# A change to a kernel

A Trainium2 kernel in Tile. Each change is traced through the code before it is run; then its result is given, and at the end why.

## The inputs

From the reference program:

~~~python
D_MODEL = 1024
BATCH = 1
SEQ = 512
DEPTH = 2
MIX_WIDTH = D_MODEL
POOL_WIDTH = MIX_WIDTH // 4
POOL_WINDOWS = (2, 4, 8, 16)
POOL_GROUPS = len(POOL_WINDOWS)
POOL_GROUP_DIM = POOL_WIDTH // POOL_GROUPS
HEAD_DIM = 64
ATTN_WIDTH = MIX_WIDTH - POOL_WIDTH
N_HEADS = ATTN_WIDTH // HEAD_DIM
DILATED_PATTERNS = ((128, 1), (512, 4), (2048, 16))
ROPE_THETA = 500000.0
ROPE_DIM = HEAD_DIM // 4
D_FF = 2816
IN_PROJ_WIDTH = POOL_WIDTH + 3 * ATTN_WIDTH
NORM_EPS = 1e-6
MASK_VALUE = -1e30
kernel_name = "hybrid_pool_dilated_attn_macaron_encoder"
_drawn_inputs = setup_inputs
def setup_inputs(seed: int = 0) -> dict:
    key = jax.random.key(seed)
    ks = jax.random.split(key, 20)
    f32 = jnp.float32
    def normal(k, shape, fan_in):
        return jax.random.normal(k, shape, f32) * (fan_in ** -0.5)
    def gain(k, shape):
        return jnp.ones(shape, f32) + 0.02 * jax.random.normal(k, shape, f32)
    x = jax.random.normal(ks[0], (BATCH, SEQ, D_MODEL), f32)
    start = jax.random.randint(ks[1], (BATCH, 1), 0, 4096, dtype=jnp.int32)
    positions = start + jnp.arange(SEQ, dtype=jnp.int32)[None, :]
    return {
        "x": x,
        "positions": positions,
        "ffn1_norm": gain(ks[2], (DEPTH, D_MODEL)),
        "ffn1_w_gate": normal(ks[3], (DEPTH, D_MODEL, D_FF), D_MODEL),
        "ffn1_w_up": normal(ks[4], (DEPTH, D_MODEL, D_FF), D_MODEL),
        "ffn1_w_down": normal(ks[5], (DEPTH, D_FF, D_MODEL), D_FF),
        "mix_norm": gain(ks[6], (DEPTH, D_MODEL)),
        "w_in": normal(ks[7], (DEPTH, D_MODEL, IN_PROJ_WIDTH), D_MODEL),
        "pool_w": normal(ks[8], (DEPTH, POOL_GROUPS, POOL_GROUP_DIM, POOL_GROUP_DIM), POOL_GROUP_DIM),
        "pool_scale": gain(ks[9], (DEPTH, POOL_WIDTH)),
        "w_out": normal(ks[10], (DEPTH, MIX_WIDTH, D_MODEL), MIX_WIDTH),
        "ffn2_norm": gain(ks[11], (DEPTH, D_MODEL)),
        "ffn2_w_gate": normal(ks[12], (DEPTH, D_MODEL, D_FF), D_MODEL),
        "ffn2_w_up": normal(ks[13], (DEPTH, D_MODEL, D_FF), D_MODEL),
        "ffn2_w_down": normal(ks[14], (DEPTH, D_FF, D_MODEL), D_FF),
        "final_norm": gain(ks[15], (D_MODEL,)),
    }
def setup_inputs(seed=0):
    import zlib
    import numpy as np
    out = dict(_drawn_inputs(seed))
    spreads = {}
    factors = {'ffn1_norm': 4.724,
     'mix_norm': 4.619,
     'pool_scale': 5.179,
     'ffn2_norm': 5.742,
     'final_norm': 2.864}
    for name, (base, spread) in spreads.items():
        noise = np.random.default_rng([zlib.crc32(name.encode()), seed]).standard_normal(out[name].shape)
        drawn = base * np.exp(spread * noise) if base else spread * noise
        out[name] = __import__('jax').numpy.asarray(drawn.astype(out[name].dtype))
    for name, factor in factors.items():
        out[name] = (out[name] * factor).astype(out[name].dtype)
    return out
~~~

## The kernel

This version passes the check below.

~~~python
import math
from contextlib import ExitStack
import numpy as np
import concourse.bass as bass
import concourse.tile as tile
from concourse import mybir
from concourse._compat import with_exitstack
F32 = mybir.dt.float32
F32R = mybir.dt.float32r
I32 = mybir.dt.int32
AF = mybir.ActivationFunctionType
ALU = mybir.AluOpType
P = 128
S = 512
D = 1024
DEPTH = 2
KD = D // P
FF = 2816
NF = FF // P
HD = 64
NH = 12
NPAIR = NH // 2
AW = NH * HD
PW = 256
EPS = 1e-6
BIG = -1.0e30
PATTERNS = ((128, 1), (512, 4), (2048, 16))
POOL_WINDOWS = (2, 4, 8, 16)
INV_FREQ = [1.0, 0.1939227432012558, 0.03760603070259094, 0.007292664609849453,
            0.0014142135623842478, 0.00027424818836152554, 5.3182957344688475e-05,
            1.0313385246263351e-05]
GW = S + 3 * P
FG = (((0, 6), (6, 11)), ((11, 17), (17, 22)))
TWO_PI = 2.0 * math.pi
C1 = 6.28125
C2 = float(np.float32(np.int32(round((TWO_PI - C1) * 2.0**21)) / 2.0**21))
C3 = TWO_PI - C1 - C2
MAGIC = 1.5 * 2.0**23
SWAP = [(i + 8 if i < 8 else i - 8 if i < 16 else i) for i in range(32)]
def shape_constants():
    p = np.arange(P)
    x = np.arange(GW)
    delta = np.abs(p[:, None] + 3 * P - x[None, :])
    count = np.zeros(delta.shape, np.int64)
    for window, dil in PATTERNS:
        count += (delta <= window // 2) & (delta % dil == 0)
    bias = np.full(delta.shape, BIG, np.float64)
    bias[count > 0] = 8.0 * np.log(count[count > 0])
    pos = np.arange(S)
    icnt = np.zeros((P, 2, S), np.float32)
    for g, w in enumerate(POOL_WINDOWS):
        lo = np.maximum(pos - w // 2, 0)
        hi = np.minimum(pos + w - 1 - w // 2, S - 1)
        icnt[(g % 2) * 64:(g % 2) * 64 + 64, g // 2, :] = 1.0 / (hi - lo + 1)
    col = np.zeros((P, 2), np.float32)
    for r in range(P):
        d = r % HD
        if d < 16:
            col[r, 0] = INV_FREQ[d % 8]
            col[r, 1] = -1.0 if d < 8 else 1.0
    return bias.astype(np.float32), icnt, col, np.eye(P, dtype=np.float32)
@with_exitstack
def trunk(ctx: ExitStack, tc: tile.TileContext, a: dict):
    nc = tc.nc
    const = ctx.enter_context(tc.tile_pool(name="const", bufs=1))
    sb = ctx.enter_context(tc.tile_pool(name="sb", bufs=1))
    psum = ctx.enter_context(tc.tile_pool(name="psum", bufs=1, space=bass.MemoryType.PSUM))
    NW, NT = 24, 28
    def t4(shape, dt, name):
        return sb.tile(shape, dt, tag="t4", name=name, bufs=NW)
    def t2(shape, dt, name):
        return sb.tile(shape, dt, tag="t2", name=name, bufs=NT)
    def t3(shape, dt, name):
        return sb.tile(shape, dt, tag="t3", name=name, bufs=8)
    def bank(tag, name):
        return psum.tile([P, S], F32, tag=tag, name=name, bufs=2)
    x = [const.tile([P, S], F32, name=f"x{c}") for c in range(KD)]
    vecs = const.tile([P, a["vecs"].shape[1]], F32, name="vecs")
    ident = const.tile([P, P], F32, name="ident")
    col = const.tile([P, 2], F32, name="col")
    gbias = const.tile([P, GW], F32, name="gbias")
    ones = const.tile([P, 1], F32, name="ones")
    npow = const.tile([P, 4], F32, name="npow")
    cosT = const.tile([P, S], F32, name="cosT")
    sinT = const.tile([P, S], F32, name="sinT")
    def gain(n, c):
        return vecs[:, n * KD + c:n * KD + c + 1]
    def pscale(l, c):
        o = (3 * DEPTH + 1) * KD + 2 * l + c
        return vecs[:, o:o + 1]
    def startup(norm):
        nc.scalar.dma_start(x[0], a["xT"][0])
        load()
        nc.gpsimd.dma_start(vecs, a["vecs"])
        for c in range(1, KD):
            (nc.scalar if c % 2 else nc.sync).dma_start(x[c], a["xT"][c])
        nc.vector.memset(ones, 1.0 / D)
        nc.vector.memset(npow, -0.5)
        norm.scaled(0)
        divide()
        flush()
        for c in range(1, KD):
            norm.scaled(c)
    def tables():
        nc.gpsimd.dma_start(ident, a["ident"])
        nc.gpsimd.dma_start(col, a["col"])
        nc.gpsimd.dma_start(gbias, a["bias"])
        pi = t2([P, S], I32, "pos_i")
        pos = a["positions"]
        nc.gpsimd.dma_start(pi, bass.AP(tensor=pos.tensor, offset=pos.offset, ap=[[0, P], [1, S]]))
        ang = t2([P, S], F32, "ang")
        k = t2([P, S], F32, "kmul")
        nc.vector.tensor_copy(ang, pi)
        nc.vector.tensor_scalar(ang, ang, col[:, 0:1], None, op0=ALU.mult)
        nc.vector.tensor_scalar(k, ang, 1.0 / TWO_PI, MAGIC, op0=ALU.mult, op1=ALU.add)
        nc.vector.tensor_scalar(k, k, MAGIC, None, op0=ALU.subtract)
        for c in (C1, C2, C3):
            nc.vector.scalar_tensor_tensor(ang, k, -c, ang, op0=ALU.mult, op1=ALU.add)
        pif = float(np.float32(3.1415925))
        nc.vector.tensor_scalar(ang, ang, pif, -pif, op0=ALU.min, op1=ALU.max)
        nc.scalar.activation(sinT, ang, AF.Sin)
        nc.scalar.activation(k, ang, AF.Sin, scale=0.5)
        nc.vector.tensor_tensor(k, k, k, op=ALU.mult)
        nc.vector.tensor_scalar(cosT, k, -2.0, 1.0, op0=ALU.mult, op1=ALU.add)
        nc.vector.tensor_scalar(sinT, sinT, col[:, 1:2], None, op0=ALU.mult)
    order = []
    for l in range(DEPTH):
        def ffn_units(i):
            gu = [(("g", i, l, f, s), a[f"gu{i}"][l, f, s], D, t4) for f in range(NF) for s in range(2)]
            dn = [[(("d", i, l, d, f0), a[f"dn{i}"][l, d, :, f0 * P:f1 * P], (f1 - f0) * P, t3)
                   for d in range(KD) for f0, f1 in part] for part in FG]
            n = NF + 2
            return gu[:n] + dn[0] + gu[n:] + dn[1]
        vu = [[(("v", l, hf, g), a["wv"][l, hf, g], 768, t4) for g in range(4)] for hf in range(2)]
        qk = [(("qk", l, p_, s), a["wqk"][l, p_, s], D, t4) for p_ in range(NPAIR) for s in range(2)]
        pu = [(("p", l, c), a["wp"][l, c], D, t4) for c in range(2)]
        wo = [(("o", l, d), a["wo"][l, d], D, t4) for d in range(KD)]
        order += ffn_units(1) + vu[0] + qk[:2] + vu[1] + pu[:1] + qk[2:] + pu[1:] + wo + ffn_units(2)
    raws, parts = [], []
    later = []
    def flush():
        todo = later[:]
        del later[:]
        for f in todo:
            f()
    AHEAD_RAW, AHEAD = 3, 2
    def load():
        key, src, n, mk = order[len(raws)]
        raw = mk([P, n], F32, f"raw{len(raws)}")
        nc.sync.dma_start(raw, src)
        raws.append(raw)
    def divide():
        i = len(parts)
        key, src, n, mk = order[i]
        hi = mk([P, n], F32R, f"whi{i}")
        nc.scalar.activation(hi, raws[i], AF.Copy)
        lo = mk([P, n], F32R, f"wlo{i}")
        raw = raws[i]
        later.append(lambda: nc.vector.tensor_tensor(lo, raw, hi.bitcast(F32), op=ALU.subtract))
        raws[i] = None
        parts.append((hi, lo))
    taken = [0]
    deferring = [False]
    def take(*key):
        i = taken[0]
        assert order[i][0] == key, (order[i][0], key)
        taken[0] += 1
        while len(parts) < min(i + AHEAD + 1, len(order)):
            while len(raws) < min(len(parts) + AHEAD_RAW, len(order)):
                load()
            divide()
            if not deferring[0]:
                flush()
        w, parts[i] = parts[i], None
        return w
    def mm3(ps, w, o, act, start, stop):
        hi, lo = w
        nc.tensor.matmul(ps, hi[:, o:o + P], act[0], start=start, stop=False)
        nc.tensor.matmul(ps, hi[:, o:o + P], act[1], start=False, stop=False)
        nc.tensor.matmul(ps, lo[:, o:o + P], act[0], start=False, stop=stop)
    def planes(t):
        return t[:, 0, :], t[:, 1, :]
    def split(dst, src, scale=None):
        hi, lo = dst
        if scale is None:
            nc.scalar.activation(hi, src, AF.Copy)
            nc.vector.tensor_tensor(lo, src, hi.bitcast(F32), op=ALU.subtract)
        else:
            nc.scalar.activation(hi, src, AF.Copy, scale=scale)
            nc.vector.scalar_tensor_tensor(lo, src, scale, hi.bitcast(F32), op0=ALU.mult, op1=ALU.subtract)
    def split_later(dst, src, then=None):
        hi, lo = dst
        nc.scalar.activation(hi, src, AF.Copy)
        def rest():
            nc.vector.tensor_tensor(lo, src, hi.bitcast(F32), op=ALU.subtract)
            if then is not None:
                then()
        later.append(rest)
    class Norm:
        def __init__(self, n, name):
            self.n, self.name, self.h, self.acc = n, name, [], None
        def scaled(self, c):
            h = planes(t4([P, 2, S], F32R, f"h_{self.name}_{c}"))
            split(h, x[c], gain(self.n, c))
            self.h.append(h)
        def chunk(self, c):
            if self.n is not None:
                self.scaled(c)
            self.square(c)
        def square(self, c):
            sq = t2([P, S], F32, f"sq_{self.name}_{c}")
            nc.scalar.activation(sq, x[c], AF.Square)
            if c == 0:
                self.acc = sq
            else:
                nc.vector.tensor_tensor(self.acc, self.acc, sq, op=ALU.add)
        def finish_col(self):
            nm = self.name
            ms = bank("D", f"ms_{nm}")
            for t in range(4):
                nc.tensor.matmul(ms[:, t:t + 1], self.acc[:, t * P:(t + 1) * P], ones,
                                 start=True, stop=True)
            r = const.tile([P, 4], F32, tag="rcol", name=f"rcol_{nm}", bufs=2)
            nc.vector.tensor_scalar(r, ms[:, 0:4], EPS, None, op0=ALU.add)
            nc.gpsimd.tensor_tensor(r, r, npow, op=ALU.pow)
            self.col = r
        def finish_row(self):
            nm = self.name
            rb = bank("D", f"rb_{nm}")
            for t in range(4):
                nc.tensor.transpose(rb[:, t * P:(t + 1) * P], self.col[:, t:t + 1].to_broadcast([P, P]), ident)
            rs = const.tile([P, S], F32, tag="rstd", name=f"rstd_{nm}", bufs=1)
            nc.vector.tensor_copy(rs, rb)
            self.row = rs
    rot = [0]
    def nextbank(name):
        t = "ABC"[rot[0] % 3]
        rot[0] += 1
        return bank(t, name)
    def ffn(which, l, norm, nxt, first=False):
        nm = f"f{which}{l}"
        acts = [None] * NF
        def gate_up(f):
            pg = nextbank(f"pg_{nm}_{f}")
            wg = take("g", which, l, f, 0)
            for k in range(KD):
                mm3(pg, wg, k * P, norm.h[k], k == 0, k == KD - 1)
            if f == 0 and first:
                for c in range(KD):
                    norm.square(c)
            if f == 0 and not first:
                norm.finish_col()
            pu = nextbank(f"pu_{nm}_{f}")
            wu = take("g", which, l, f, 1)
            for k in range(KD):
                mm3(pu, wu, k * P, norm.h[k], k == 0, k == KD - 1)
            if f == 0 and first:
                norm.finish_col()
            if f == 0:
                norm.finish_row()
            g = t2([P, S], F32, f"gs_{nm}_{f}")
            u = t2([P, S], F32, f"us_{nm}_{f}")
            nc.vector.tensor_tensor(g, pg, norm.row, op=ALU.mult)
            nc.scalar.activation(g, g, AF.Silu)
            nc.vector.tensor_tensor(u, pu, norm.row, op=ALU.mult)
            nc.vector.tensor_tensor(u, u, g, op=ALU.mult)
            act = (t2([P, S], F32R, f"ah_{nm}_{f}"), t2([P, S], F32R, f"al_{nm}_{f}"))
            split(act, u)
            acts[f] = act
        def down(d, groups):
            f_first, f_last = groups[0][0], groups[-1][1] - 1
            ps = nextbank(f"pd_{nm}_{d}_{f_first}")
            for (f0, f1) in groups:
                w = take("d", which, l, d, f0)
                for f in range(f0, f1):
                    mm3(ps, w, (f - f0) * P, acts[f], f == f_first, f == f_last)
            nc.vector.scalar_tensor_tensor(x[d], ps, 0.5, x[d], op0=ALU.mult, op1=ALU.add)
        for f in range(NF // 2 + 1):
            gate_up(f)
        for d in range(KD):
            down(d, FG[0])
        for f in range(NF // 2 + 1, NF):
            gate_up(f)
        for d in range(KD):
            down(d, FG[1])
            nxt.chunk(d)
    def mix(l, norm, nxt):
        nm = f"m{l}"
        rc = const.tile([P, S], F32, tag="rc", name=f"rc_{nm}")
        rsn = const.tile([P, S], F32, tag="rsn", name=f"rsn_{nm}")
        h = norm.h
        kk, qq, vv = {}, {}, {}
        y = [None] * KD
        yh = [None] * KD
        def values(half):
            tags = "AABB"
            ps = [bank(tags[t], f"pv_{nm}_{half}_{t}") for t in range(4)]
            for g in range(4):
                hi, lo = take("v", l, half, g)
                for t in range(4):
                    for k in (2 * g, 2 * g + 1):
                        o = (k % 2) * 384
                        for n, (p_, q_) in enumerate(((0, hi), (0, lo), (1, hi))):
                            nc.tensor.matmul(ps[t][:, :384], h[k][p_][:, t * P:(t + 1) * P], q_[:, o:o + 384],
                                             start=(k == 0 and n == 0), stop=(k == KD - 1 and n == 2))
                if g < 3:
                    yield
            if half == 0:
                norm.finish_col()
            for t in range(4):
                yield "tail"
                v = t3([P, 6, 2, HD], F32R, f"v_{nm}_{half}_{t}")
                src = ps[t][:, :384].rearrange("p (h d) -> p h d", d=HD)
                rcol = norm.col[:, t:t + 1]
                nc.scalar.activation(v[:, :, 0, :], src, AF.Copy, scale=rcol)
                nc.vector.scalar_tensor_tensor(v[:, :, 1, :], src, rcol, v[:, :, 0, :].bitcast(F32),
                                               op0=ALU.mult, op1=ALU.subtract)
                vv[half, t] = v
        def project(w, ps):
            for k in range(KD):
                mm3(ps, w, k * P, h[k], k == 0, k == KD - 1)
                if k % 2 and k < KD - 1:
                    yield
        def qk(pr, s, before=None, tag="A"):
            name = f"{'qk'[s]}_{nm}_{pr}"
            ps = bank(tag, f"pp_{name}")
            yield from project(take("qk", l, pr, s), ps)
            if before is not None:
                before()
                yield "tail"
            t = t2([P, S], F32, f"ra_{name}")
            sh = t2([P, S], F32, f"rb_{name}")
            nc.vector.tensor_tensor(t, ps, rc, op=ALU.mult)
            nc.vector.stream_shuffle(sh, ps, SWAP)
            nc.gpsimd.tensor_tensor(sh, sh, rsn, op=ALU.mult)
            nc.gpsimd.tensor_tensor(t, t, sh, op=ALU.add)
            hl = t4([P, 2, S], F32R, f"hl_{name}")
            yield "tail"
            yield
            def stacks():
                for j in range(2):
                    hd = 2 * pr + j
                    src = hl[j * HD:(j + 1) * HD].bitcast(F32)
                    if s == 0:
                        st = t4([P, 2, S], F32R, f"qq_{nm}_{hd}")
                        nc.sync.dma_start(st[0:HD].bitcast(F32), src)
                        nc.sync.dma_start(st[HD:P].bitcast(F32), src)
                        qq[hd] = st
                    else:
                        st = t2([P, S], F32R, f"kk_{nm}_{hd}")
                        nc.sync.dma_start(st[0:HD].bitcast(F32), src[:, 0, :])
                        nc.sync.dma_start(st[HD:P].bitcast(F32), src[:, 1, :])
                        kk[hd] = st
            split_later(planes(hl), t, stacks)
        den, nmx, ex, pp, po, rden = {}, {}, {}, {}, {}, {}
        def scores(hd, it):
            name = f"{nm}_{hd}"
            if it == 0:
                den[hd] = const.tile([P, 4], F32, tag="den", name=f"den_{name}", bufs=3)
                nmx[hd] = const.tile([P, 4], F32, tag="nmx", name=f"nmx_{name}", bufs=3)
                ex[hd] = []
            ps = bank("B", f"ps_{name}_{it}")
            for z in range(2):
                nc.tensor.matmul(ps, qq[hd][:, z, it * P:(it + 1) * P], kk[hd], start=(z == 0), stop=(z == 1))
            e = t2([P, S], F32, f"e_{name}_{it}")
            o = (3 - it) * P
            nc.vector.tensor_tensor_reduce(e, ps, gbias[:, o:o + S], -0.125, 3.0e38,
                                           ALU.add, ALU.min, nmx[hd][:, it:it + 1])
            nc.scalar.activation(e, e, AF.Exp, bias=nmx[hd][:, it:it + 1], scale=-1.0,
                                 accum_out=den[hd][:, it:it + 1])
            ex[hd].append(e)
        def weigh(hd, jt):
            name = f"{nm}_{hd}"
            pt = bank("C", f"pt_{name}_{jt}")
            for it in range(4):
                nc.tensor.transpose(pt[:, it * P:(it + 1) * P], ex[hd][it][:, jt * P:(jt + 1) * P], ident)
            t = (t2([P, S], F32R, f"ph_{name}_{jt}"), t2([P, S], F32R, f"pl_{name}_{jt}"))
            split_later(t, pt)
            pp[hd, jt] = t
            if jt == 3:
                pr, j = divmod(hd, 2)
                if j == 0:
                    rden[pr] = t2([P, 4, 2, HD], F32, f"rden_{nm}_{pr}")
                r = const.tile([P, 4], F32, tag="rd", name=f"rd_{name}", bufs=2)
                nc.vector.reciprocal(r, den[hd])
                nc.vector.tensor_copy(rden[pr][:, :, j, :], r.unsqueeze(2).to_broadcast([P, 4, HD]))
        def gather(hd, jt):
            if jt == 0:
                po[hd] = bank("D", f"po_{nm}_{hd}")
            v, (ph, pl) = vv[hd // 6, jt], pp.pop((hd, jt))
            wide = lambda: nc.tensor.matmul(po[hd], v[:, hd % 6].rearrange("p z d -> p (z d)"), ph,
                                            start=(jt == 0), stop=(jt == 3))
            if jt < 3:
                wide()
            nc.tensor.matmul(po[hd][0:HD], v[:, hd % 6, 0, :], pl, start=False, stop=False)
            if jt == 3:
                wide()
                combine(hd)
        def combine(hd):
            pr, j = divmod(hd, 2)
            name = f"{nm}_{hd}"
            if j == 0:
                y[2 + pr] = t2([P, S], F32, f"y_{nm}_{pr}")
            y0 = y[2 + pr]
            tl = t2([P, S], F32, f"tl_{name}")
            nc.scalar.activation(tl[0:HD], po[hd][HD:P], AF.Copy)
            later.append(lambda: nc.vector.tensor_tensor(y0[j * HD:(j + 1) * HD], po[hd][0:HD], tl[0:HD],
                                                         op=ALU.add))
        def normalise(pr):
            rd = bank("D", f"rdt_{nm}_{pr}")
            for it in range(4):
                nc.tensor.transpose(rd[:, it * P:(it + 1) * P], rden[pr][:, it].rearrange("p j d -> p (j d)"), ident)
            later.append(lambda: nc.vector.tensor_tensor(y[2 + pr], y[2 + pr], rd, op=ALU.mult))
        def prepare(c):
            yh[c] = planes(t4([P, 2, S], F32R, f"yh_{nm}_{c}"))
            split_later(yh[c], y[c])
        def pool(c, tag="A"):
            name = f"pool_{nm}_{c}"
            ps = bank(tag, f"pp_{name}")
            yield from project(take("p", l, c), ps)
            W = S + 16
            v = t4([P, W], F32, f"v_{name}")
            nc.gpsimd.memset(v[:, 0:8], 0.0)
            nc.gpsimd.memset(v[:, S + 8:W], 0.0)
            nc.vector.tensor_tensor(v[:, 8:S + 8], ps, norm.row, op=ALU.mult)
            ic = t2([P, S], F32, f"ic_{name}")
            nc.sync.dma_start(ic, a["icnt"][:, c])
            raw = t2([P, P], F32, f"pwr_{name}")
            nc.gpsimd.memset(raw, 0.0)
            for g in range(2):
                nc.sync.dma_start(raw[g * 64:(g + 1) * 64, g * 64:(g + 1) * 64], a["pool_w"][l, 2 * c + g])
            s = t4([P, W], F32, f"s_{name}")
            r = t4([P, W], F32, f"r_{name}")
            add = lambda o, i, sh, lo, n: nc.gpsimd.tensor_tensor(
                o[:, lo:lo + n], i[:, lo - sh[0]:lo - sh[0] + n], i[:, lo + sh[1]:lo + sh[1] + n], op=ALU.add)
            add(s, v, (1, 0), 1, W - 1)
            if c == 0:
                add(r, s, (1, 1), 8, S)
                first, second = s, r
            else:
                add(r, s, (1, 1), 2, W - 3)
                add(s, r, (2, 2), 4, W - 7)
                add(r, s, (4, 4), 8, S)
                first, second = s, r
            yield "tail"
            yield
            yield
            m = t2([P, S], F32, f"m_{name}")
            nc.vector.tensor_tensor(m[0:64], first[0:64, 8:S + 8], ic[0:64], op=ALU.mult)
            nc.vector.tensor_tensor(m[64:P], second[64:P, 8:S + 8], ic[64:P], op=ALU.mult)
            nc.vector.tensor_tensor(m, m, v[:, 8:S + 8], op=ALU.subtract)
            pw = (t2([P, P], F32R, f"pwh_{name}"), t2([P, P], F32R, f"pwl_{name}"))
            split_later(pw, raw)
            yield
            d = (t2([P, S], F32R, f"dh_{name}"), t2([P, S], F32R, f"dl_{name}"))
            split_later(d, m)
            yield
            yield
            po_ = bank("D", f"po_{name}")
            mm3(po_, pw, 0, d, True, True)
            yc = t2([P, S], F32, f"y_{name}")
            nc.scalar.activation(yc, po_, AF.Copy, scale=pscale(l, c))
            y[c] = yc
        wo, pso = {}, {}
        def out(d, ks):
            if d not in wo:
                wo[d] = take("o", l, d)
                pso[d] = bank("AABBC"[d], f"po_{nm}_{d}") if d < 5 else nextbank(f"po_{nm}_{d}")
            for k in ks:
                mm3(pso[d], wo[d], k * P, yh[k], k == 0, k == 7)
        def residual(d):
            nc.vector.tensor_tensor(x[d], pso[d], x[d], op=ALU.add)
            nxt.chunk(d)
        live = []
        def advance():
            said = []
            for g in list(live):
                said.append(next(g, "end"))
                if said[-1] == "end":
                    live.remove(g)
            return said
        def run(gen):
            live.append(gen)
            while True:
                flush()
                if advance()[-1] is not None:
                    break
        def scaled_tables():
            norm.finish_row()
            nc.vector.tensor_tensor(rc, cosT, norm.row, op=ALU.mult)
            nc.vector.tensor_tensor(rsn, sinT, norm.row, op=ALU.mult)
        deferring[0] = True
        run(values(0))
        run(qk(0, 0, before=scaled_tables, tag="C"))
        run(qk(0, 1, tag="C"))
        run(values(1))
        run(pool(0, tag="C"))
        run(qk(1, 0, tag="C"))
        fill = [qk(1, 1)]
        for p_ in range(2, NPAIR):
            fill += [qk(p_, 0), qk(p_, 1)]
        fill += [pool(1)]
        plan = {(9, 1): (0,), (9, 2): (2,), (9, 3): (3,), (10, 0): (4,), (10, 2): (5,), (11, 2): (1,), (12, 2): (6,)}
        work = {(10, 0): ((0, (0, 2)),), (10, 1): ((1, (0, 2)),), (10, 2): ((0, (3, 4)),), (10, 3): ((1, (3, 4)),),
                (11, 0): ((0, (5,)),), (11, 1): ((1, (5,)),), (11, 3): ((0, (1,)), (1, (1,))),
                (12, 0): ((2, (0, 2, 3)),), (12, 1): ((2, (4, 5, 1)),),
                (12, 2): ((3, (0, 2, 3)),), (12, 3): ((3, (4, 5, 1)),)}
        for s in range(NH + 1):
            if s < len(fill):
                live.append(fill[s])
            for q in range(4):
                if s < NH:
                    scores(s, q)
                flush()
                if q < 2 and s > 1:
                    gather(s - 2, q + 2)
                if q == 0 and s >= 4 and s % 2 == 0:
                    normalise((s - 4) // 2)
                for c in plan.get((s, q), ()):
                    prepare(c)
                for d, ks in work.get((s, q), ()):
                    out(d, ks)
                advance()
                if s > 0:
                    weigh(s - 1, q)
                    if q > 1:
                        gather(s - 1, q - 2)
        assert not live
        flush()
        gather(NH - 1, 2)
        out(0, (6,))
        out(1, (6,))
        gather(NH - 1, 3)
        flush()
        normalise(NPAIR - 1)
        flush()
        prepare(7)
        flush()
        out(2, (6,))
        out(3, (6,))
        out(4, (0, 2, 3, 4, 5, 1, 6))
        deferring[0] = False
        flush()
        for d in range(5):
            out(d, (7,))
            residual(d)
        for d in range(5, KD):
            out(d, (0, 2, 3, 4, 5, 1, 6, 7))
            residual(d)
    norms = [[Norm(3 * l + i, f"n{l}{i}") for i in range(3)] for l in range(DEPTH)]
    last = Norm(None, "nf")
    with tc.manual_schedule():
        startup(norms[0][0])
        tables()
        for l in range(DEPTH):
            n1, n2, n3 = norms[l]
            ffn(1, l, n1, n2, l == 0)
            mix(l, n2, n3)
            ffn(2, l, n3, norms[l + 1][0] if l + 1 < DEPTH else last)
        last.finish_col()
        last.finish_row()
        for c in range(KD):
            nc.vector.scalar_tensor_tensor(x[c], x[c], gain(3 * DEPTH, c), last.row, op0=ALU.mult, op1=ALU.mult)
            nc.sync.dma_start(a["out"][c], x[c])
def kernel(**inputs):
    import concourse.bacc as bacc
    from concourse.bass_utils import run_bass_kernel_spmd
    v = {k: np.asarray(t) for k, t in inputs.items()}
    L = DEPTH
    arrays = {}
    def tiles(w, m=P):
        l, k, n = w.shape
        return w.reshape(l, k // P, P, n // m, m).transpose(0, 3, 2, 1, 4)
    arrays["xT"] = v["x"][0].T.reshape(KD, P, S)
    arrays["positions"] = v["positions"]
    for i in (1, 2):
        g, u = tiles(v[f"ffn{i}_w_gate"]), tiles(v[f"ffn{i}_w_up"])
        arrays[f"gu{i}"] = np.stack([g, u], axis=2).reshape(L, NF, 2, P, D)
        arrays[f"dn{i}"] = tiles(v[f"ffn{i}_w_down"]).reshape(L, KD, P, FF)
    w = v["w_in"]
    arrays["wp"] = tiles(w[:, :, :PW]).reshape(L, 2, P, D)
    q = tiles(w[:, :, PW:PW + AW]).reshape(L, NPAIR, P, D)
    k = tiles(w[:, :, PW + AW:PW + 2 * AW]).reshape(L, NPAIR, P, D)
    arrays["wqk"] = np.stack([q, k], axis=2)
    wv = tiles(w[:, :, PW + 2 * AW:], 384)
    arrays["wv"] = wv.reshape(L, 2, P, 4, 2 * 384).transpose(0, 1, 3, 2, 4)
    arrays["wo"] = tiles(v["w_out"]).reshape(L, KD, P, D)
    arrays["pool_w"] = v["pool_w"]
    rows = []
    for l in range(L):
        rows += [v["ffn1_norm"][l], v["mix_norm"][l], v["ffn2_norm"][l]]
    rows.append(v["final_norm"])
    gains = np.concatenate(rows).reshape(-1, P).T
    ps = v["pool_scale"].reshape(-1, P).T
    arrays["vecs"] = np.concatenate([gains, ps], axis=1)
    arrays["bias"], arrays["icnt"], arrays["col"], arrays["ident"] = shape_constants()
    nc = bacc.Bacc("TRN2", target_bir_lowering=False, num_devices=1)
    feed, args = {}, {}
    for name, t in arrays.items():
        t = np.ascontiguousarray(t)
        feed[f"in_{name}"] = t
        args[name] = nc.dram_tensor(f"in_{name}", t.shape, mybir.dt.from_np(t.dtype), kind="ExternalInput").ap()
    args["out"] = nc.dram_tensor("out", (KD, P, S), F32, kind="ExternalOutput").ap()
    with tile.TileContext(nc) as tc:
        trunk(tc, args)
    r = run_bass_kernel_spmd(nc, [feed], core_ids=[0])
    return np.asarray(r.results[0]["out"]).reshape(D, S).T.reshape(1, S, D)
~~~

## The check

Each version is built for the chip and then run in the instruction-level simulator with its race detector on. The run must end, and the outputs must be finite and agree with the reference within bounds. A version can fail by a data race, a semaphore race, a deadlock, NaN or inf, wrong values, a read of memory that it has not written, or a refusal by the build. The simulator fills memory that was never written with NaN and refuses most reads of bytes that still belong to an earlier tile. Tile gives a tile its slot at its first write; tiles of one tag take their slots in the order in which the code first writes them, while other ready work may be reordered; a deadlock over slots is found when the kernel is built.

## Change 1, to the kernel above

~~~diff
--- before.py
+++ after.py
@@ -65,7 +65,7 @@
     const = ctx.enter_context(tc.tile_pool(name="const", bufs=1))
     sb = ctx.enter_context(tc.tile_pool(name="sb", bufs=1))
     psum = ctx.enter_context(tc.tile_pool(name="psum", bufs=1, space=bass.MemoryType.PSUM))
-    NW, NT = 24, 28
+    NW, NT, WARM = 24, 28, 10
     def t4(shape, dt, name):
         return sb.tile(shape, dt, tag="t4", name=name, bufs=NW)
     def t2(shape, dt, name):
@@ -90,24 +90,35 @@
         return vecs[:, o:o + 1]
     def startup(norm):
         nc.scalar.dma_start(x[0], a["xT"][0])
-        load()
+        load(2)
         nc.gpsimd.dma_start(vecs, a["vecs"])
-        for c in range(1, KD):
-            (nc.scalar if c % 2 else nc.sync).dma_start(x[c], a["xT"][c])
         nc.vector.memset(ones, 1.0 / D)
         nc.vector.memset(npow, -0.5)
-        norm.scaled(0)
-        divide()
-        flush()
+        idle = t2([P, S], F32, "idle")
+        nc.gpsimd.memset(idle, 0.0)
+        spark = t2([P, S], F32R, "spark")
+        nc.scalar.activation(spark, idle, AF.Copy)
         for c in range(1, KD):
+            nc.scalar.dma_start(x[c], a["xT"][c])
+        load()
+        warm = bank("D", "warm")
+        for _ in range(WARM):
+            nc.tensor.matmul(warm, spark[:, 0:P], spark, start=True, stop=True)
+        for c in range(KD):
             norm.scaled(c)
+            if c < 2:
+                divide(c)
+                flush()
+            if c == 5:
+                divide()
+                flush()
     def tables():
-        nc.gpsimd.dma_start(ident, a["ident"])
-        nc.gpsimd.dma_start(col, a["col"])
-        nc.gpsimd.dma_start(gbias, a["bias"])
+        nc.scalar.dma_start(ident, a["ident"])
+        nc.scalar.dma_start(col, a["col"])
+        nc.scalar.dma_start(gbias, a["bias"])
         pi = t2([P, S], I32, "pos_i")
         pos = a["positions"]
-        nc.gpsimd.dma_start(pi, bass.AP(tensor=pos.tensor, offset=pos.offset, ap=[[0, P], [1, S]]))
+        nc.scalar.dma_start(pi, bass.AP(tensor=pos.tensor, offset=pos.offset, ap=[[0, P], [1, S]]))
         ang = t2([P, S], F32, "ang")
         k = t2([P, S], F32, "kmul")
         nc.vector.tensor_copy(ang, pi)
@@ -144,21 +155,29 @@
         for f in todo:
             f()
     AHEAD_RAW, AHEAD = 3, 2
-    def load():
+    def load(pieces=1):
         key, src, n, mk = order[len(raws)]
         raw = mk([P, n], F32, f"raw{len(raws)}")
-        nc.sync.dma_start(raw, src)
+        for z in range(pieces):
+            o, e = z * n // pieces, (z + 1) * n // pieces
+            nc.sync.dma_start(raw[:, o:e], src[:, o:e])
         raws.append(raw)
-    def divide():
-        i = len(parts)
+    def divide(half=None):
+        i = len(parts) - 1 if half == 1 else len(parts)
         key, src, n, mk = order[i]
-        hi = mk([P, n], F32R, f"whi{i}")
-        nc.scalar.activation(hi, raws[i], AF.Copy)
-        lo = mk([P, n], F32R, f"wlo{i}")
+        if half == 1:
+            hi, lo = parts[i]
+        else:
+            hi = mk([P, n], F32R, f"whi{i}")
+            lo = mk([P, n], F32R, f"wlo{i}")
+            parts.append((hi, lo))
+        o, e = (0, n) if half is None else (half * n // 2, (half + 1) * n // 2)
         raw = raws[i]
-        later.append(lambda: nc.vector.tensor_tensor(lo, raw, hi.bitcast(F32), op=ALU.subtract))
-        raws[i] = None
-        parts.append((hi, lo))
+        nc.scalar.activation(hi[:, o:e], raw[:, o:e], AF.Copy)
+        later.append(lambda: nc.vector.tensor_tensor(lo[:, o:e], raw[:, o:e], hi[:, o:e].bitcast(F32),
+                                                     op=ALU.subtract))
+        if half != 0:
+            raws[i] = None
     taken = [0]
     deferring = [False]
     def take(*key):
@@ -198,11 +217,12 @@
         later.append(rest)
     class Norm:
         def __init__(self, n, name):
-            self.n, self.name, self.h, self.acc = n, name, [], None
+            self.n, self.name, self.h, self.acc = n, name, [None] * KD, None
+            self.order = list(range(KD))
         def scaled(self, c):
             h = planes(t4([P, 2, S], F32R, f"h_{self.name}_{c}"))
             split(h, x[c], gain(self.n, c))
-            self.h.append(h)
+            self.h[c] = h
         def chunk(self, c):
             if self.n is not None:
                 self.scaled(c)
@@ -210,7 +230,7 @@
         def square(self, c):
             sq = t2([P, S], F32, f"sq_{self.name}_{c}")
             nc.scalar.activation(sq, x[c], AF.Square)
-            if c == 0:
+            if self.acc is None:
                 self.acc = sq
             else:
                 nc.vector.tensor_tensor(self.acc, self.acc, sq, op=ALU.add)
@@ -240,24 +260,14 @@
     def ffn(which, l, norm, nxt, first=False):
         nm = f"f{which}{l}"
         acts = [None] * NF
-        def gate_up(f):
-            pg = nextbank(f"pg_{nm}_{f}")
-            wg = take("g", which, l, f, 0)
-            for k in range(KD):
-                mm3(pg, wg, k * P, norm.h[k], k == 0, k == KD - 1)
-            if f == 0 and first:
-                for c in range(KD):
-                    norm.square(c)
-            if f == 0 and not first:
-                norm.finish_col()
-            pu = nextbank(f"pu_{nm}_{f}")
-            wu = take("g", which, l, f, 1)
-            for k in range(KD):
-                mm3(pu, wu, k * P, norm.h[k], k == 0, k == KD - 1)
-            if f == 0 and first:
-                norm.finish_col()
-            if f == 0:
-                norm.finish_row()
+        def product(f, s):
+            ps = nextbank(f"p{'gu'[s]}_{nm}_{f}")
+            w = take("g", which, l, f, s)
+            ks = norm.order if f == 0 else range(KD)
+            for n, k in enumerate(ks):
+                mm3(ps, w, k * P, norm.h[k], n == 0, n == KD - 1)
+            return ps
+        def activate(f, pg, pu):
             g = t2([P, S], F32, f"gs_{nm}_{f}")
             u = t2([P, S], F32, f"us_{nm}_{f}")
             nc.vector.tensor_tensor(g, pg, norm.row, op=ALU.mult)
@@ -267,6 +277,23 @@
             act = (t2([P, S], F32R, f"ah_{nm}_{f}"), t2([P, S], F32R, f"al_{nm}_{f}"))
             split(act, u)
             acts[f] = act
+        def gate_up(f):
+            activate(f, product(f, 0), product(f, 1))
+        def gate_up_first():
+            pg0 = product(0, 0)
+            if first:
+                for c in range(KD):
+                    norm.square(c)
+            else:
+                norm.finish_col()
+            pu0 = product(0, 1)
+            if first:
+                norm.finish_col()
+                tables()
+            pg1 = product(1, 0)
+            norm.finish_row()
+            activate(0, pg0, pu0)
+            activate(1, pg1, product(1, 1))
         def down(d, groups):
             f_first, f_last = groups[0][0], groups[-1][1] - 1
             ps = nextbank(f"pd_{nm}_{d}_{f_first}")
@@ -275,7 +302,8 @@
                 for f in range(f0, f1):
                     mm3(ps, w, (f - f0) * P, acts[f], f == f_first, f == f_last)
             nc.vector.scalar_tensor_tensor(x[d], ps, 0.5, x[d], op0=ALU.mult, op1=ALU.add)
-        for f in range(NF // 2 + 1):
+        gate_up_first()
+        for f in range(2, NF // 2 + 1):
             gate_up(f)
         for d in range(KD):
             down(d, FG[0])
@@ -412,7 +440,10 @@
                 nc.tensor.transpose(rd[:, it * P:(it + 1) * P], rden[pr][:, it].rearrange("p j d -> p (j d)"), ident)
             later.append(lambda: nc.vector.tensor_tensor(y[2 + pr], y[2 + pr], rd, op=ALU.mult))
         def prepare(c):
-            yh[c] = planes(t4([P, 2, S], F32R, f"yh_{nm}_{c}"))
+            if c in (1, 6, 7):
+                yh[c] = (t2([P, S], F32R, f"yhh_{nm}_{c}"), t2([P, S], F32R, f"yhl_{nm}_{c}"))
+            else:
+                yh[c] = planes(t4([P, 2, S], F32R, f"yh_{nm}_{c}"))
             split_later(yh[c], y[c])
         def pool(c, tag="A"):
             name = f"pool_{nm}_{c}"
@@ -443,6 +474,7 @@
                 add(r, s, (4, 4), 8, S)
                 first, second = s, r
             yield "tail"
+            yield
             yield
             yield
             m = t2([P, S], F32, f"m_{name}")
@@ -500,10 +532,10 @@
         for p_ in range(2, NPAIR):
             fill += [qk(p_, 0), qk(p_, 1)]
         fill += [pool(1)]
-        plan = {(9, 1): (0,), (9, 2): (2,), (9, 3): (3,), (10, 0): (4,), (10, 2): (5,), (11, 2): (1,), (12, 2): (6,)}
+        plan = {(9, 1): (0,), (9, 2): (2,), (9, 3): (3,), (10, 0): (4,), (10, 2): (5,), (12, 0): (1,), (12, 2): (6,)}
         work = {(10, 0): ((0, (0, 2)),), (10, 1): ((1, (0, 2)),), (10, 2): ((0, (3, 4)),), (10, 3): ((1, (3, 4)),),
-                (11, 0): ((0, (5,)),), (11, 1): ((1, (5,)),), (11, 3): ((0, (1,)), (1, (1,))),
-                (12, 0): ((2, (0, 2, 3)),), (12, 1): ((2, (4, 5, 1)),),
+                (11, 1): ((0, (5,)),), (11, 3): ((1, (5,)),),
+                (12, 0): ((2, (0, 2, 3)),), (12, 1): ((2, (4, 5)), (0, (1,))),
                 (12, 2): ((3, (0, 2, 3)),), (12, 3): ((3, (4, 5, 1)),)}
         for s in range(NH + 1):
             if s < len(fill):
@@ -529,39 +561,56 @@
         flush()
         gather(NH - 1, 2)
         out(0, (6,))
-        out(1, (6,))
+        out(1, (1, 6))
         gather(NH - 1, 3)
         flush()
         normalise(NPAIR - 1)
         flush()
         prepare(7)
         flush()
-        out(2, (6,))
+        out(2, (1, 6))
         out(3, (6,))
         out(4, (0, 2, 3, 4, 5, 1, 6))
         deferring[0] = False
         flush()
-        for d in range(5):
-            out(d, (7,))
+        nxt.order = [0, 5, 1, 6, 2, 7, 3, 4]
+        for d in nxt.order:
+            out(d, (7,) if d < 5 else (0, 2, 3, 4, 5, 1, 6, 7))
             residual(d)
-        for d in range(5, KD):
-            out(d, (0, 2, 3, 4, 5, 1, 6, 7))
-            residual(d)
+    def finale(norm):
+        tok = [bank("ABCD"[i // 2], f"tok{i}") for i in range(6)]
+        gx = [None] * KD
+        def turn(c):
+            for t in range(3):
+                nc.tensor.transpose(tok[2 * t + c // 4][:, c % 4 * P:(c % 4 + 1) * P], gx[c][:, t * P:(t + 1) * P], ident)
+        for c in range(KD):
+            gx[c] = t2([P, S], F32, f"gx{c}")
+            nc.scalar.activation(gx[c], x[c], AF.Copy, scale=gain(3 * DEPTH, c))
+            turn(c)
+        norm.finish_col()
+        tok += [bank("ABCD"[i // 2], f"tok{i}") for i in range(6, 8)]
+        for c in range(KD):
+            nc.tensor.transpose(tok[6 + c // 4][:, c % 4 * P:(c % 4 + 1) * P], gx[c][:, 3 * P:], ident)
+        for i in range(8):
+            t, e = divmod(i, 2)
+            o = t2([P, S], F32, f"o{i}")
+            scale = norm.col[:, t:t + 1]
+            if e == 0:
+                nc.scalar.activation(o, tok[i], AF.Copy, scale=scale)
+                nc.scalar.dma_start(a["out"][t, :, :S], o)
+            else:
+                nc.vector.tensor_scalar(o, tok[i], scale, None, op0=ALU.mult)
+                nc.sync.dma_start(a["out"][t, :, S:], o)
     norms = [[Norm(3 * l + i, f"n{l}{i}") for i in range(3)] for l in range(DEPTH)]
     last = Norm(None, "nf")
     with tc.manual_schedule():
         startup(norms[0][0])
-        tables()
         for l in range(DEPTH):
             n1, n2, n3 = norms[l]
             ffn(1, l, n1, n2, l == 0)
             mix(l, n2, n3)
             ffn(2, l, n3, norms[l + 1][0] if l + 1 < DEPTH else last)
-        last.finish_col()
-        last.finish_row()
-        for c in range(KD):
-            nc.vector.scalar_tensor_tensor(x[c], x[c], gain(3 * DEPTH, c), last.row, op0=ALU.mult, op1=ALU.mult)
-            nc.sync.dma_start(a["out"][c], x[c])
+        finale(last)
 def kernel(**inputs):
     import concourse.bacc as bacc
     from concourse.bass_utils import run_bass_kernel_spmd
@@ -600,8 +649,8 @@
         t = np.ascontiguousarray(t)
         feed[f"in_{name}"] = t
         args[name] = nc.dram_tensor(f"in_{name}", t.shape, mybir.dt.from_np(t.dtype), kind="ExternalInput").ap()
-    args["out"] = nc.dram_tensor("out", (KD, P, S), F32, kind="ExternalOutput").ap()
+    args["out"] = nc.dram_tensor("out", (S // P, P, D), F32, kind="ExternalOutput").ap()
     with tile.TileContext(nc) as tc:
         trunk(tc, args)
     r = run_bass_kernel_spmd(nc, [feed], core_ids=[0])
-    return np.asarray(r.results[0]["out"]).reshape(D, S).T.reshape(1, S, D)
+    return np.asarray(r.results[0]["out"]).reshape(1, S, D)
~~~

### Trace

1. Hunks, in order.
   - `NW, NT, WARM` adds only a loop count.
   - `startup` uses `load(2)`, moves the x DMAs, adds `idle` and `spark` (t2), ten matmuls into `warm` (tag D), and `divide(0)`, `divide(1)`, `divide()`.
   - `tables` moves its four DMAs to the scalar queue.
   - `load(pieces)` and `divide(half)` cut a raw tile into column halves.
   - `Norm` makes `h` a fixed list, adds `order`, and `square` tests `self.acc is None`.
   - `ffn` gains `product`, `activate` and `gate_up_first`, which holds three products before `finish_row`. `tables()` is called there.
   - `prepare` puts yh 1, 6 and 7 in t2 pairs.
   - `pool` gets one more `yield`. `plan` and `work` are shifted.
   - The tail of `mix` goes by `nxt.order = [0, 5, 1, 6, 2, 7, 3, 4]`.
   - `finale` transposes to token order through banks A to D, and `out` becomes (4, 128, 1024).

2. Startup halves. `load(2)` writes columns 0:512 and 512:1024 of raw0. At c=0 `divide(0)` has i=0, writes hi[:, 0:512] and appends the pair, and raws[0] stays. At c=1 `divide(1)` has i=len(parts)-1=0 and takes 512:1024, then clears raws[0]. At c=5 `divide()` has i=1, and raws[1] was loaded by the plain `load()`. The lambda's `o`, `e`, `raw` belong to each call, so late flushing sees the right slices. The first `take` then finds len(parts)=2, loads raws up to 5 and divides one. All bytes are written before product(0,0).

3. Warm-up. `idle` is memset on GpSimd in SBUF, and `spark` is written by ScalarE as F32R. The matmul is [128,128] by [128,512] into one bank, with start=True each time. The values are zero and nobody reads `warm`. Tag D has two slots, and `ms` and `rb` follow after the warm matmuls are done. No fault.

4. Is `ident` written before its first read? `finish_row` in `gate_up_first` is after `tables()`, which issues the ident DMA. `finish_col` reads `ones` and `npow`, memset in startup. The Sin activations wait for `ang` on VectorE, which waits for `pi` and the `finish_col` result. Those depend on pu0's matmuls, whose weights were divided earlier. No cycle appears.

5. Three open products. For the first ffn, rot starts at 0: pg0 A, pu0 B, pg1 C, pu1 A again. Each tag has two slots, so pu1 has A's second. Activate(0) frees A and B. `norm.h` is complete in startup. For later norms `order` covers all eight indices, with start at n==0 and stop at n==7, so each sum is opened and closed once.

6. Pool timing. pool(1) is fill[9], so its first advance is (9,0). Three project yields, one "tail", three plain yields, m at the 8th, d at the 9th, nothing at the 10th, and `po_` with y[1] at the 11th, which is (11,2). `prepare(1)` at (12,0) follows it, and its low half flushes at (12,1) before `out(0, (1,))`. The old plan point (11,2) would have been too early, and it was moved. pool(0) finishes at (0,2), before the first gather opens a D bank. `assert not live` holds.

7. Does every output chunk get all eight k?
   - d=0: 0,2 / 3,4 / 5 / 1 / 6 / 7.
   - d=1: 0,2 / 3,4 / 5 / 1,6 / 7.
   - d=2: 0,2,3 / 4,5 / 1,6 / 7.
   - d=3: 0,2,3 / 4,5,1 / 6 / 7.
   - d=4: seven in one call, then 7.
   Start is k=0 first and stop k=7 last in each. The sums are right.

8. Weight order in the tail. d=0..4 are taken before the loop, and 5, 6, 7 are taken in rising order inside `[0, 5, 1, 6, 2, 7, 3, 4]`. The assert in `take` is met.

9. Which banks do 5, 6 and 7 take, and are those free at that point in the new order? `out` gives d<5 the tags `"AABBC"[d]`: pso[0], pso[1] on A, pso[2], pso[3] on B, pso[4] on C. The rest use `nextbank`. Calls per ffn: `gate_up_first` 4, f=2..11 gives 20, f=12..21 gives 20, `down` 8+8. The total is 60, so rot is 60 on entry to the first mix, and 60 % 3 = 0. So d=5 is A, d=6 is B, d=7 is C. With 3 calls in mix and 60 per ffn, the second layer enters its mix at 183, again 0 mod 3.

10. The tail by hand, each tag with `bufs=2`.
    - d=0: `out(0, (7,))` stops, and `residual(0)` reads pso[0]; one A slot is released.
    - d=5: A, in the released slot. Runs.
    - d=1: stops and is read; A has a slot free.
    - d=6: B. The B slots are held by pso[2], opened at (12,0), and pso[3], opened at (12,2). Their last matmuls are `out(2, (7,))` and `out(3, (7,))`, and their readers are `residual(2)` and `residual(3)`, all later in the order list than d=6.
    So the first matmul of d=6 needs a B slot that only a later TensorE instruction can lead to freeing. In the old loop d=0..4 were all read before d=5, so B was empty.

11. Could something free B earlier? The last scores bank is at s=11 and is read by its reduce, but two slots are two slots: pso[2] and pso[3] took them afterwards. `residual(2)` must follow `out(2, (7,))`, since it names the same tile. The escape would be moving `out(2, (7,))` with `residual(2)`, or `out(3, (7,))` with `residual(3)`, ahead of d=6's matmuls. The whole body is under `with tc.manual_schedule():`, whose name and the hand-placed `later`/`flush` work point to the written order per engine. The Trainium skill ("TensorE: Matmul & The Clock Gate") says matmuls start and complete in program order and only LDWEIGHTS are pulled ahead, so the chip gives no escape. If the builder did reorder ready work here, this cycle would vanish.

12. Yh in t2. Chunks 1, 6 and 7 add up to six t2 tiles of the 28 and free three t4. At (12,0) few e and p tiles remain, with the scores over. No blockage is visible from this count, though it was not totalled exactly.

13. `finale`. tok0..5 take A,A,B,B,C,C, and first writes are tok0, tok2, tok4 at c=0 and tok1, tok3, tok5 at c=4, matching each tag's order. `ms` takes one D slot. tok6 takes the other, and tok7 waits for `ms` to be read by a VectorE op that depends on nothing later. The block for token tile t and chunk c lands at columns c*128 of row block t, and the per-partition scale `norm.col[:, t:t+1]` is per token. The output [4,128,1024] reshapes to (1,512,1024) correctly. PSUM is touched only by TensorE, ScalarE and VectorE.

14. Weighing. Values, coverage and first writes all close. The one fault found is the bank cycle at d=6 in the first mix: B is full with pso[2] and pso[3] and can be emptied only by matmuls written after. Under written order it is certain and is met while the kernel is built. The forecast is a deadlock over slots, with the remaining doubt on whether the manual schedule may move ready matmuls forward.

Verdict before the run: it deadlocks (chance of passing: 27 in 100).

### Result

The version deadlocked.

~~~text
DeadlockException: Deadlock detected!
Tile po_m0_6_4765 (needed by I-4766, InstMatmult from kernel.py::197) is waiting for a slot of tag 'B' of pool 'psum' (bufs=2); all of that tag's slots are held by po_m0_2_4538, po_m0_3_4592.
If the tiles on a line above must be live at the same time, raise bufs= for their tag or give some of them another tag.
  line 653, in kernel: with tile.TileContext(nc) as tc:
~~~

## Trying a fix

Step 10 found it: po_m0_6_4765 is d=6 on tag 'B', and the holders po_m0_2_4538 and po_m0_3_4592 are pso[2] and pso[3]. A repair must close and read one of them before d=6; exchanging 1 and 2 in `nxt.order` does so.

~~~diff
--- before.py
+++ after.py
@@ -574,5 +574,5 @@
         deferring[0] = False
         flush()
-        nxt.order = [0, 5, 1, 6, 2, 7, 3, 4]
+        nxt.order = [0, 5, 2, 6, 1, 7, 3, 4]
         for d in nxt.order:
             out(d, (7,) if d < 5 else (0, 2, 3, 4, 5, 1, 6, 7))
~~~

Now d=2 releases a B slot before d=6; d=0 still releases A for d=5, and d=7 takes the C slot beside pso[4]. Weights 5, 6, 7 stay in rising order, and t4 peaks at about 23 of 24, as before the exchange. The next norm adds its chunks in this same list's order. What the deadlock may have hidden is the second layer, `finale` and the simulator run; by count their banks close, so a pass is likely. Chance of passing: 84 in 100.

The patched version passed the check.

The pass confirms that the patch cures the fault: `residual(2)` now frees a B slot before d=6. It adds no other order and gives up nothing but the places of chunks 1 and 2; it was not run on a chip. "A repair must close and read one of them before d=6" is too strong: in `out`, tag A for d=6 would also do, with slots freed by `residual(5)` and `residual(1)`.

## Why change 1 failed

A tag with `bufs=2` cannot hold a third live tile; the rule is in the message and in `bank`. Under `manual_schedule` the build did not move the freeing work ahead of the waiting matmul. Before the change, the loop over d=0..4 read all five open accumulators before d=5 took a bank, so the rotation in `nextbank` was harmless there.

On a chip. The build stops while the instructions are being ordered, so no program exists and nothing reaches a chip.

The trace in hindsight. The forecast was right, and steps 9 and 10 decided it: their count of the calls and their hand-run of the tail both hold. Step 4 gives a false reason: `ang` is made from `pi` and `col` and only follows the VectorE add of `finish_col` in the written order, and the DMA into `pi` does not depend on pu0's matmuls; its conclusion that no cycle appears there stands. Step 11 and step 14 left open whether the manual schedule could move ready matmuls forward; the deadlock shows that it did not do so here. Step 12 rested on an estimate ("not totalled exactly"). The patched version keeps the t2 pairs for chunks 1, 6 and 7, the extra `yield`, the startup halves and `finale`, and it passed, so that doubt is settled as far as the check goes.

To carry over. When a change reorders a loop that closes and reads tiles opened earlier, such as PSUM accumulators, list for each step which tiles of each tag are still in use. Where the build keeps the written order, as here, check that a newly opened tile's tag has a slot that is unused or freed by work that need not follow the waiting instruction, directly or through other work, by a dependency or by the written order on any engine; work out rotating tags from the actual call count.
